# A change to a kernel

A Trainium2 kernel in Tile for eight cores. Each change is traced through the code before it is run; then its result is given, and at the end why.

## The inputs

From the reference program:

~~~python
D_MODEL = 1024
BATCH = 1
SEQ = 512
DEPTH = 1
CHUNK = 64
N_META = 16
HEAD_DIM = 64
N_Q_HEADS = 8
N_KV_HEADS = 2
Q_PER_KV = N_Q_HEADS // N_KV_HEADS
ATTN_WIDTH = N_Q_HEADS * HEAD_DIM
KV_WIDTH = N_KV_HEADS * HEAD_DIM
WINDOW = 128
WINDOW_CHUNKS = WINDOW // CHUNK
LRU_WIDTH = D_MODEL // 2
LRU_BLOCKS = 8
LRU_BLOCK = LRU_WIDTH // LRU_BLOCKS
CONV_WIDTH = 4
LRU_C = 8.0
MIX_WIDTH = ATTN_WIDTH + LRU_WIDTH
IN_WIDTH = ATTN_WIDTH + 2 * KV_WIDTH + 2 * LRU_WIDTH
D_FF = 2816
EPS = 1e-6
ATTN_SCALE = HEAD_DIM ** -0.5
NEG_INF = -1e30
kernel_name = "hymba_rglru_swa_sink_macaron"
_drawn_inputs = setup_float32
def setup_float32(seed: int = 0) -> dict:
    key = jax.random.key(0)
    ks = jax.random.split(key, 26)
    f32 = jnp.float32
    def nrm(k, shape, scale):
        return jax.random.normal(k, shape, f32) * scale
    def gain(k, shape):
        return 1.0 + 0.05 * jax.random.normal(k, shape, f32)
    a0 = jax.random.uniform(ks[14], (DEPTH, LRU_WIDTH), f32, minval=0.9, maxval=0.999)
    sig = a0 ** (1.0 / LRU_C)
    lru_lambda = jnp.log(sig) - jnp.log1p(-sig)
    return {
        "x": nrm(ks[0], (BATCH, SEQ, D_MODEL), 1.0),
        "meta_tokens": nrm(ks[1], (N_META, D_MODEL), 1.0),
        "ffn1_norm": gain(ks[2], (DEPTH, D_MODEL)),
        "ffn1_w_gate": nrm(ks[3], (DEPTH, D_MODEL, D_FF), D_MODEL ** -0.5),
        "ffn1_w_up": nrm(ks[4], (DEPTH, D_MODEL, D_FF), D_MODEL ** -0.5),
        "ffn1_w_down": nrm(ks[5], (DEPTH, D_FF, D_MODEL), D_FF ** -0.5),
        "mix_norm": gain(ks[6], (DEPTH, D_MODEL)),
        "w_in": nrm(ks[7], (DEPTH, D_MODEL, IN_WIDTH), D_MODEL ** -0.5),
        "attn_sinks": nrm(ks[8], (DEPTH, N_Q_HEADS), 1.0),
        "conv_w": nrm(ks[9], (DEPTH, CONV_WIDTH, LRU_WIDTH), CONV_WIDTH ** -0.5),
        "conv_b": nrm(ks[10], (DEPTH, LRU_WIDTH), 0.02),
        "lru_wa": nrm(ks[11], (DEPTH, LRU_BLOCKS, LRU_BLOCK, LRU_BLOCK), LRU_BLOCK ** -0.5),
        "lru_ba": nrm(ks[12], (DEPTH, LRU_BLOCKS, LRU_BLOCK), 0.02),
        "lru_wx": nrm(ks[13], (DEPTH, LRU_BLOCKS, LRU_BLOCK, LRU_BLOCK), LRU_BLOCK ** -0.5),
        "lru_bx": nrm(ks[15], (DEPTH, LRU_BLOCKS, LRU_BLOCK), 0.02),
        "lru_lambda": lru_lambda,
        "attn_out_norm": gain(ks[16], (DEPTH, ATTN_WIDTH)),
        "lru_out_norm": gain(ks[17], (DEPTH, LRU_WIDTH)),
        "w_out": nrm(ks[18], (DEPTH, MIX_WIDTH, D_MODEL), MIX_WIDTH ** -0.5),
        "ffn2_norm": gain(ks[19], (DEPTH, D_MODEL)),
        "ffn2_w_gate": nrm(ks[20], (DEPTH, D_MODEL, D_FF), D_MODEL ** -0.5),
        "ffn2_w_up": nrm(ks[21], (DEPTH, D_MODEL, D_FF), D_MODEL ** -0.5),
        "ffn2_w_down": nrm(ks[22], (DEPTH, D_FF, D_MODEL), D_FF ** -0.5),
        "final_norm": gain(ks[23], (D_MODEL,)),
    }
def setup_float32(seed=0):
    import zlib
    import numpy as np
    out = dict(_drawn_inputs(seed))
    spreads = {}
    factors = {'attn_sinks': 8.0, 'lru_ba': 8.0, 'lru_bx': 8.0, 'ffn2_norm': 3.917}
    for name, (base, spread) in spreads.items():
        noise = np.random.default_rng([zlib.crc32(name.encode()), seed]).standard_normal(out[name].shape)
        drawn = base * np.exp(spread * noise) if base else spread * noise
        out[name] = __import__('jax').numpy.asarray(drawn.astype(out[name].dtype))
    for name, factor in factors.items():
        out[name] = (out[name] * factor).astype(out[name].dtype)
    return out
def setup_inputs():
    return {k: jnp.asarray(v).astype(jnp.bfloat16) for k, v in setup_float32(0).items()}
~~~

## The kernel

This version passes the check below. Parts that the changes do not touch are left out, as marked.

~~~python
import math
from concourse import mybir
import concourse.bass as bass
from concourse.libnrt import PhysicalAddress
from concourse.masks import make_identity
from concourse.kernels.custom_comms.operand import DstId, remote_transfer
from concourse.replica_groups import get_dma_mask_from_physical, logical_to_physical_core_id
BF = mybir.dt.bfloat16
F = mybir.dt.float32
A = mybir.AluOpType
AF = mybir.ActivationFunctionType
AX = mybir.AxisListType
G8 = [list(range(8))]
EPS = 1e-6
FS = (128, 128, 96)
HW = (272, 256)
LN_EXP = "natural_log_exp_and_others"
def input_shard_spec():
    C = ("core_a", "core_b", "hbm")
    return {
        "ffn1_w_gate": (None, None, C),
        "ffn1_w_up": (None, None, C),
        "ffn1_w_down": (None, C, None),
        "ffn2_w_gate": (None, None, C),
        "ffn2_w_up": (None, None, C),
        "ffn2_w_down": (None, C, None),
    }
def kernel(tc, ins, outs):
    nc = tc.nc
    out = outs[0]
    V, S, P, T, Q = nc.vector, nc.scalar, nc.gpsimd, nc.tensor, nc.sync
    x, meta = ins["x"], ins["meta_tokens"]
    with tc.sbuf_pool(name="sb", bufs=1) as sb, \
# ... lines 34 to 36 left out
        with tc.manual_schedule():
            def bank(name, dt=F, n=512):
                return pp.tile([128, n], dt, name=name, tag="b")
            def dep(a, b, why="order"):
                tc.add_manual_dep(a.ins, b.ins.name, mybir.DependencyInfo(mybir.DependencyClass.Sync, mybir.DependencyReason.DATA), reason=why)
            bigs = []
            def big(out_, in_, after=None):
                i = Q.dma_start(out=out_, in_=in_)
                if len(bigs) >= 3:
                    dep(i, bigs[-3])
                if after is not None:
                    dep(i, after)
                bigs.append(i)
                return i
            S.preload_act_table(AF.Silu)
            zer = sb.tile([128, 180], BF, name="zer")
            V.memset(zer[:], 0.0)
            ones = sb.tile([128, 128], BF, name="ones")
            V.memset(ones[:], 1.0)
            hA_ = ph.tile([128, 512], F, name="hA", tag="hA")
            hB_ = ph.tile([128, 512], F, name="hB", tag="hB")
            hT = [t[:, 0:332].rearrange("p (c r) -> p c r", c=4) for t in (hA_, hB_)]
            def hcol(c):
                return hT[c // 4][:, c % 4, :]
            def warm2(n):
                t = bank("wm")
                for _ in range(n):
                    T.matmul(t[:, 0:180], ones[:], zer[:], start=True, stop=True)
            def warm(n, fresh=False, after=None):
                for k in range(n):
                    m = T.matmul(hA_[:, 332:512], ones[:], zer[:], start=fresh, stop=fresh, skip_group_check=True)
                    if after is not None and k == 0:
                        dep(m, after)
            xn = [sb.tile([128, 2, 1024], BF, name=f"xn{i}", tag=f"u{i}") for i in range(2)]
            xb = {3: xn[0][:, 0, :], 2: xn[0][:, 1, :], 1: xn[1][:, 0, :], 0: xn[1][:, 1, :]}
            xv = x[0, :, :].rearrange("(s b t) d -> b s t d", s=8, b=4)
            mn = sb.tile([16, 1024], BF, name="mn")
            par = sb.tile([52, 128], BF, name="par")
            wg1 = sb.tile([128, 8, 352], BF, name="wg1", tag="wg")
            wu1 = sb.tile([128, 8, 352], BF, name="wu1", tag="wu")
            wd1 = sb.tile([128, 3, 1024], BF, name="wd1", tag="wd1")
# ... lines 78 to 89 left out
            ident = sb.tile([128, 128], BF, name="ident")
            make_identity(nc, ident[:])
            epst = sb.tile([128, 1], F, name="epst")
            V.memset(epst[:], EPS)
            ssx = sb.tile([128, 5], F, name="ssx")
            V.memset(ssx[:], 0.0)
            nhalf = sb.tile([128, 5], F, name="nhalf")
            V.memset(nhalf[:], -0.5)
            tiny = sb.tile([128, 1], F, name="tiny")
            V.memset(tiny[:], 1.0 + 1.2e-7)
            den = sb.tile([128, 4], F, name="den")
            ssf = sb.tile([128, 4], F, name="ssf")
            sel16 = sb.tile([128, 16], BF, name="sel16")
            self_ = sb.tile([128, 16], F, name="self_")
            V.tensor_reduce(out=self_[:], in_=ident[:].rearrange("p (r m) -> p m r", r=8), axis=AX.X, op=A.add)
            V.tensor_scalar(out=sel16[:], in0=self_[:], scalar1=0.5, scalar2=None, op0=A.mult)
            selB = sb.tile([128, 2, 32], BF, name="selB")
# ... lines 107 to 109 left out
            gsel = sb.tile([128, 4, 32], F, name="gsel")
            gself = sb.tile([128, 32], F, name="gself")
            V.tensor_reduce(out=gself[:], in_=ident[:].rearrange("p (q m) -> p m q", q=4), axis=AX.X, op=A.add)
            V.tensor_copy(out=gsel[:], in_=gself[:].unsqueeze(1).to_broadcast([128, 4, 32]))
            id2 = sb.tile([128, 64], BF, name="id2")
            V.tensor_tensor(out=id2[:], in0=ident[:, 0:64], in1=ident[:, 64:128], op=A.add)
            sel3 = sb.tile([24, 3], BF, name="sel3")
            sel3f = sb.tile([24, 3], F, name="sel3f")
            V.tensor_reduce(out=sel3f[:], in_=ident[0:24, 0:24].rearrange("p (r m) -> p m r", r=8), axis=AX.X, op=A.add)
            V.tensor_scalar(out=sel3[:], in0=sel3f[:], scalar1=0.5, scalar2=None, op0=A.mult)
            ind = sb.tile([4, 332], BF, name="ind")
            V.tensor_copy(out=ind[:].rearrange("p (b r) -> p b r", b=4), in_=ident[0:4, 0:4].unsqueeze(2).to_broadcast([4, 4, 83]))
            V.memset(den[:], 0.0)
            mtab = sb.tile([128, 8], BF, name="mtab")
            V.memset(mtab[:], 0.0)
            V.memset(mtab[:, 0:1], -1e30 / 128)
            mrow = sb.tile([128, 128], BF, name="mrow")
# ... lines 127 to 129 left out
            xl = sb.tile([120, 1024], BF, name="xl")
            P.memset(xl[64:96, :], 0.0)
            qb = sb.tile([128, 4, 128], BF, name="qb")
            P.memset(qb[:], 0.0)
            oA = [sb.tile([128, 1024], BF, name=f"oA{i}") for i in range(4)]
            xt = sb.tile([128, 4, 86], BF, name="xt")
            P.memset(xt[:, :, 0:3], 0.0)
            b0 = sb.tile([128, 4, 64], F, name="b0")
            P.memset(b0[:], 0.0)
            d0 = sb.tile([128, 4, 9], F, name="d0")
# ... lines 140 to 147 left out
            rx = sb.tile([128, 5], F, name="rx")
            xnT = sb.tile([128, 8, 528], BF, name="xnT")
            g1 = sb.tile([128, 8], F, name="g1")
            def sumsq(col, src, n, eng):
                junk = wk.tile([128, 1024], BF, name="junk", bufs=2)
                if eng is S:
                    S.activation(out=junk[0:n], in_=src, func=AF.Square, accum_out=ssx[0:n, col:col + 1])
                else:
                    V.scalar_tensor_tensor(out=junk[0:n], in0=src, scalar=1.0, in1=src, op0=A.mult, op1=A.mult,
                                           accum_out=ssx[0:n, col:col + 1])
            def rstd(c0, c1):
                P.tensor_scalar(out=rx[:, c0:c1], in0=ssx[:, c0:c1], scalar1=1.0 / 1024, scalar2=EPS, op0=A.mult, op1=A.add)
                P.tensor_tensor(out=rx[:, c0:c1], in0=rx[:, c0:c1], in1=nhalf[:, c0:c1], op=A.pow)
            rbc = sb.tile([128, 528], F, name="rbc")
            def diag(col, n):
                dg = wk.tile([128, 128], BF, name="dg", bufs=5)
                V.tensor_scalar(out=dg[0:n, 0:n], in0=ident[0:n, 0:n], scalar1=rx[0:n, col:col + 1], scalar2=None, op0=A.mult)
                return dg
            def bcast(c0, c1, dgs):
                t = bank("rbc")
                for n, (a0, m, dg) in enumerate(dgs):
                    T.matmul(t[:, a0 - c0:a0 - c0 + m], ones[0:m, :], dg[0:m, 0:m], start=(n == 0), stop=(n == len(dgs) - 1),
                             skip_group_check=True)
                S.copy(out=rbc[:, c0:c1], in_=t[:, 0:c1 - c0])
            def xmm(b):
                ts = []
                for h in range(2):
                    t = bank("xt")
                    for c in range(4):
                        T.matmul(t[:, 128 * c:128 * c + 128], xb[b][:, 512 * h + 128 * c:512 * h + 128 * c + 128], ident[:],
                                 start=(c == 0), stop=(c == 3))
                    ts.append(t)
                return ts
            def xev(b, ts, h, eng):
                c0 = 16 + 128 * (3 - b)
                t = ts[h]
                if eng is V:
                    V.tensor_tensor(out=xnT[:, 4 * h:4 * h + 4, c0:c0 + 128], in0=t[:].rearrange("p (c r) -> p c r", c=4),
                                    in1=g1[:, 4 * h:4 * h + 4].unsqueeze(2).to_broadcast([128, 4, 128]), op=A.mult)
                else:
                    for c in range(4):
                        S.activation(out=xnT[:, 4 * h + c, c0:c0 + 128], in_=t[:, 128 * c:128 * c + 128], func=AF.Copy,
                                     scale=g1[:, 4 * h + c:4 * h + c + 1])
# ... lines 191 to 208 left out
            msel = sb.tile([128, 1], F, name="msel")
            V.tensor_copy(out=msel[:], in_=mtab[:, bass.ds(pid, 1)])
            V.tensor_scalar(out=mrow[:], in0=mrow[:], scalar1=msel[:], scalar2=None, op0=A.mult)
            rsel = sb.tile([120, 83], BF, name="rsel")
# ... lines 213 to 218 left out
            wqs = [sb.tile([128, 4, 512], BF, name=f"wqs{i}", tag=f"u{i}") for i in range(2)]
            wr = sb.tile([128, 8, 1280], BF, name="wr")
# ... lines 221 to 230 left out
            cb = sb.tile([4, 128], BF, name="cb")
            ba = sb.tile([4, 128], BF, name="ba")
            bx = sb.tile([4, 128], BF, name="bx")
# ... lines 234 to 236 left out
            act1 = sb.tile([128, 3, 528], BF, name="act1")
            actm = sb.tile([128, 3, 40], BF, name="actm")
            pm = sb.tile([40, 1024], BF, name="pm")
            pb = [sb.tile([128, 1024], BF, name=f"pb{b}", tag=f"pb{b}") for b in range(4)]
            rm = sb.tile([128, 1024], BF, name="rm")
            rh = sb.tile([24, 1024], BF, name="rh")
            rb = [sb.tile([128, 1024], BF, name=f"rb{b}", tag=f"rb{b}") for b in range(4)]
            rb0 = [sb.tile([128, 512], BF, name=f"rc0{h}", tag=f"rc0{h}") for h in range(2)]
            pb0 = [sb.tile([128, 512], BF, name=f"pc0{h}", tag=f"pc0{h}") for h in range(2)]
            def mm_half(w_, ts, mv, width):
                for k in range(8):
                    for f in range(3):
                        n = FS[f]
                        T.matmul(ts[f][0:n, 0:width], w_[:, k, 128 * f:128 * f + n], mv(k), start=(k == 0), stop=(k == 7),
                                 skip_group_check=True)
            def gsilu(f, gs, c0, width):
                n = FS[f]
                sg = wk.tile([128, 272], F, name="sg", bufs=6)
                V.tensor_tensor(out=sg[0:n, 0:width], in0=gs[f][0:n, 0:width], in1=rbc[0:n, c0:c0 + width], op=A.mult)
                S.activation(out=sg[0:n, 0:width], in_=sg[0:n, 0:width], func=AF.Silu)
                return sg
            def glu(f, sg, us, dst, width):
                n = FS[f]
                V.tensor_tensor(out=dst, in0=us[f][0:n, 0:width], in1=sg[0:n, 0:width], op=A.mult)
            def rcopy(e, dst, src, rs):
                if rs is None:
                    return V.tensor_copy(out=dst, in_=src) if e is V else S.copy(out=dst, in_=src)
                if e is V:
                    return V.tensor_scalar(out=dst, in0=src, scalar1=rs, scalar2=None, op0=A.mult)
                return S.activation(out=dst, in_=src, func=AF.Copy, scale=rs)
            def down(act_ap, wd, m, dst, rs=None):
                for c0, c1, e in ((0, 512, V), (512, 1024, S)):
                    t = bank("dn")
                    for f in range(3):
                        n = FS[f]
                        T.matmul(t[0:m, 0:c1 - c0], act_ap(f)[0:n], wd[0:n, f, c0:c1], start=(f == 0), stop=(f == 2))
                    rcopy(e, dst[0:m, c0:c1], t[0:m, 0:c1 - c0], rs)
            def down_mm(act_ap, wd, c0, c1):
                t = bank("dn")
                for f in range(3):
                    n = FS[f]
                    T.matmul(t[:, 0:c1 - c0], act_ap(f)[0:n], wd[0:n, f, c0:c1], start=(f == 0), stop=(f == 2))
                return t
            def mmf(w_, t, f, mv, width):
                n = FS[f]
                for k in range(8):
                    T.matmul(t[0:n, 0:width], w_[:, k, 128 * f:128 * f + n], mv(k), start=(k == 0), stop=(k == 7))
# ... lines 284 to 287 left out
            dgc = sb.tile([128, 16, 128], BF, name="dgc")
            us = []
            sgs = [gsilu(f, gs, 0, 272) for f in range(3)]
            def glu0(f):
                n = FS[f]
                glu(f, sgs[f], us, act1[0:n, f, 0:272], 272)
                V.tensor_tensor(out=actm[0:n, f, 0:16], in0=act1[0:n, f, 0:16], in1=rbc[0:n, 0:16], op=A.mult)
                V.tensor_tensor(out=actm[0:n, f, 16:40].rearrange("p (s j) -> p s j", s=8),
                                in0=act1[0:n, f, 0:128].rearrange("p (s t) -> p s t", s=8)[:, :, 13:16],
                                in1=rbc[0:n, 0:128].rearrange("p (s t) -> p s t", s=8)[:, :, 13:16], op=A.mult)
# ... lines 298 to 312 left out
            par_sb = sb.tile([128, 52], F, name="par_sb")
# ... lines 314 to 320 left out
            wab = sb.tile([128, 4, 128], BF, name="wab")
            wxb = sb.tile([128, 4, 128], BF, name="wxb")
# ... lines 323 to 327 left out
            def dgcp(i0, i1):
                for i in range(i0, i1):
                    P.tensor_scalar(out=dgc[:, i, :], in0=ident[:], scalar1=par_sb[:, 32 + i:33 + i], scalar2=None, op0=A.mult)
            def wload(w_, nm_):
                wv = ins[nm_][0].rearrange("(b h) i j -> h i b j", h=2)
                for h in range(2):
                    P.dma_start(out=w_[64 * h:64 * h + 64, :, 64 * h:64 * h + 64], in_=wv[h])
# ... lines 335 to 337 left out
            wq = [sb.tile([128, 4, 512], BF, name=f"wq{i}", tag=f"w{i}") for i in range(2)]
            def fold_win(k):
                V.tensor_scalar(out=wr[:, k, :], in0=wr[:, k, :], scalar1=gmix[:, k:k + 1], scalar2=None, op0=A.mult)
            gm8 = sb.tile([128, 8], F, name="gm8")
            V.tensor_scalar(out=gm8[:], in0=gmix, scalar1=0.125, scalar2=None, op0=A.mult)
            def fold_wq(k, e=V):
                if e is S:
                    S.activation(out=wq[k // 4][:, k % 4, :].rearrange("p (j h d) -> p j h d", j=4, h=2),
                                 in_=wqs[k // 4][:, k % 4, :].rearrange("p (h j d) -> p j h d", h=2, j=4),
                                 func=AF.Copy, scale=gm8[:, k:k + 1])
                    return
                V.tensor_scalar(out=wq[k // 4][:, k % 4, :].rearrange("p (j h d) -> p j h d", j=4, h=2),
                                in0=wqs[k // 4][:, k % 4, :].rearrange("p (h j d) -> p j h d", h=2, j=4),
                                scalar1=gmix[:, k:k + 1], scalar2=0.125, op0=A.mult, op1=A.mult)
            wo = sb.tile([128, 8, 1024], BF, name="wo")
            def fold_wo(k):
                g_ = ga[:, k:k + 1] if k < 4 else gl[:, k - 4:k - 3]
                V.tensor_scalar(out=wo[:, k, :], in0=wo[:, k, :], scalar1=g_, scalar2=None, op0=A.mult)
            for k in range(2):
                fold_win(k)
            with tc.collective(replica_groups=G8, shared_outs=[rm[:], rh[:]] + [r[:] for r in rb[1:] + rb0], sems=7) as cc:
                def send1(b):
                    i2 = cc.remote_dma_broadcast_einops(rb[b][:], pb[b][:], remote_sem=cc.sems[2 + b], rearrange="R (S p) f -> S (R p) f")
                    cc.wait_inc(cc.sems[2 + b], i2, acquire=[rb[b][:]])
                def blk(b):
                    return lambda f: act1[:, f, 16 + 128 * (3 - b):144 + 128 * (3 - b)]
                def hsum(b):
                    for c in range(8):
                        src = rb[b][:, 128 * c:128 * c + 128] if b else rb0[c // 4][:, 128 * (c % 4):128 * (c % 4) + 128]
                        T.matmul(hcol(c)[:, 16 * b:16 * b + 16], src, sel16[:],
                                 start=False, stop=(b == 0 and c % 4 == 3), skip_group_check=True)
                gs = []
                mv1 = lambda k: xnT[:, k, 272:528]
# ... lines 371 to 375 left out
                sgs = [gsilu(f, gs, 272, 256) for f in range(3)]
                i0 = cc.remote_dma_broadcast_einops(rm[:], pm[0:16, :], remote_sem=cc.sems[0], repeat="R p f -> S (R p) f")
                i1 = cc.remote_dma_broadcast_einops(rh[:], pm[16:40, :], remote_sem=cc.sems[1], rearrange="R (S p) f -> S (R p) f")
                cc.wait_inc(cc.sems[0], i0, acquire=[rm[:]])
                cc.wait_inc(cc.sems[1], i1, acquire=[rh[:]])
                dgcp(11, 13)
                fold_win(2)
# ... lines 383 to 403 left out
                wg2 = sb.tile([128, 8, 352], BF, name="wg2", tag="wg")
                wu2 = sb.tile([128, 8, 352], BF, name="wu2", tag="wu")
                wd2 = sb.tile([128, 3, 1024], BF, name="wd2", tag="wd2")
# ... lines 407 to 415 left out
                send1(1)
                tb = down_mm(blk(0), wd1, 0, 512)
                rcopy(V, pb0[0][:], tb[:], rx[:, 4:5])
                tb = down_mm(blk(0), wd1, 512, 768)
                rcopy(S, pb0[1][:, 0:256], tb[:, 0:256], rx[:, 4:5])
                tb = down_mm(blk(0), wd1, 768, 1024)
                ev0 = rcopy(S, pb0[1][:, 256:512], tb[:, 0:256], rx[:, 4:5])
                for h in range(2):
                    i2 = cc.remote_dma_broadcast_einops(rb0[h][:], pb0[h][:], remote_sem=cc.sems[(2, 6)[h]], rearrange="R (S p) f -> S (R p) f")
                    cc.wait_inc(cc.sems[(2, 6)[h]], i2, acquire=[rb0[h][:]])
                for i in range(4):
                    big(wo[:, 4 + i, :], ins["w_out"][0, 512 + 128 * i:640 + 128 * i, :], after=ev0)
# ... lines 428 to 439 left out
                snk_b = sb.tile([128, 4], BF, name="snk_b")
                for h in range(2):
                    P.dma_start(out=snk_b[64 * h:64 * h + 64, :], in_=ins["attn_sinks"][0, 4 * h:4 * h + 4].partition_broadcast(64))
                gfin = sb.tile([128, 256], BF, name="gfin")
                for q in range(4):
                    P.dma_start(out=gfin[32 * q:32 * q + 32, :], in_=ins["final_norm"][256 * q:256 * q + 256].partition_broadcast(32))
                sp = sb.tile([128, 4], F, name="sp")
                spm = sb.tile([128, 4], F, name="spm")
# ... lines 448 to 453 left out
            hb = sb.tile([128, 8, 83], BF, name="hb")
            sq = sb.tile([128, 8, 83], BF, name="sq")
            V.tensor_copy(out=hb[:, 0:4, :], in_=hT[0])
            S.copy(out=hb[:, 4:8, :], in_=hT[1])
            V.tensor_tensor(out=sq[:, 0:4, :], in0=hb[:, 0:4, :], in1=hb[:, 0:4, :], op=A.mult)
            S.activation(out=sq[:, 4:8, :], in_=hT[1], func=AF.Square)
            xp = bank("xp")
            xpv = xp[:, 0:332].rearrange("p (b r) -> p b r", b=4)
            def xproj(b):
                for c in range(8):
                    T.matmul(xpv[:, b, :], wr[:, c, 256 + 128 * b:384 + 128 * b], hb[:, c, :],
                             start=(b == 0 and c == 0), stop=(b == 3 and c == 7), skip_group_check=True)
            xproj(0)
            ssb = bank("ssb")
# ... lines 468 to 476 left out
            r1 = sb.tile([128, 83], F, name="r1")
            S.activation(out=r1[:], in_=ssb[:, 0:83], func=AF.Ln, bias=epst[:], scale=1.0 / 1024)
            S.activation(out=r1[:], in_=r1[:], func=AF.Exp, scale=-0.5)
            kt = sb.tile([128, 83], BF, name="kt")
            vt = sb.tile([83, 128], BF, name="vt")
            r1n = sb.tile([83, 1], F, name="r1n")
            r1q = sb.tile([128, 1], F, name="r1q")
            rj = sb.tile([128, 83], F, name="rj")
            kAll = sb.tile([128, 8, 64], BF, name="kAll")
            vAll = sb.tile([64, 8, 128], BF, name="vAll")
            cAll = sb.tile([128, 8, 8], F, name="cAll")
            cs_ = sb.tile([128, 8], F, name="cs_")
            with tc.collective(replica_groups=G8, shared_outs=[kAll[:], vAll[:], cAll[:]], sems=3) as cc:
                V.tensor_tensor(out=xt[:, :, 22:86], in0=xpv[:, :, 0:64], in1=r1[:, 0:64].unsqueeze(1).to_broadcast([128, 4, 64]), op=A.mult)
                gate_i = V.tensor_tensor(out=xt[:, :, 3:22], in0=xpv[:, :, 64:83], in1=r1[:, 64:83].unsqueeze(1).to_broadcast([128, 4, 19]), op=A.mult)
                V.tensor_tensor(out=kt[:], in0=kv[:, 0:83], in1=r1[:], op=A.mult)
                i0 = cc.remote_dma_broadcast_einops(kAll[:], kt[:, 0:64], remote_sem=cc.sems[0], repeat="R p f -> S p R f")
                cc.wait_inc(cc.sems[0], i0, acquire=[kAll[:]])
                V.scalar_tensor_tensor(out=rj[:, 0:64], in0=r1[:, 0:64], scalar=1.0, in1=id2[:], op0=A.mult, op1=A.mult, accum_out=r1q[:])
                V.scalar_tensor_tensor(out=rj[0:83, :], in0=r1[0:83, :], scalar=1.0, in1=ident[0:83, 0:83], op0=A.mult, op1=A.mult, accum_out=r1n[:])
# ... lines 497 to 500 left out
                kpr = sb.tile([128, 64], BF, name="kpr")
                vpr = sb.tile([80, 128], BF, name="vpr")
# ... lines 503 to 508 left out
                for b in range(2):
                    for c in range(8):
                        T.matmul(qpv[:, b, :], wq[c // 4][:, c % 4, 128 * b:128 * b + 128], hb[:, c, 0:64],
                                 start=(b == 0 and c == 0), stop=False, skip_group_check=True)
                xc_p = bank("xc_p")
                xcv = xc_p[:, 0:332].rearrange("p (b r) -> p b r", b=4)
# ... lines 515 to 518 left out
                for b in range(4):
                    for k in range(4):
                        T.matmul(xcv[:, b, :], dgc[:, 4 * k + b, :], xt[:, b, k:k + 83], start=False, stop=(b == 3 and k == 3), skip_group_check=True)
                xc = sb.tile([128, 4, 83], BF, name="xc")
                S.copy(out=xc[:], in_=xcv)
                for b in range(2, 4):
                    for c in range(8):
                        T.matmul(qpv[:, b, :], wq[c // 4][:, c % 4, 128 * b:128 * b + 128], hb[:, c, 0:64],
                                 start=(b == 0 and c == 0), stop=(b == 3 and c == 7), skip_group_check=True)
                for h in range(2):
                    ps = slice(64 * h, 64 * h + 64)
# ... lines 530 to 532 left out
                nm = sb.tile([128, 4], F, name="nm")
                pr = sb.tile([128, 4, 144], BF, name="pr")
                es = sb.tile([128, 4], F, name="es")
# ... lines 536 to 558 left out
                for b in range(4):
                    for c in range(8):
                        T.matmul(gpv[:, b, :], wr[:, c, 768 + 128 * b:896 + 128 * b], hb[:, c, 0:64],
                                 start=(b == 0 and c == 0), stop=(b == 3 and c == 7), skip_group_check=True)
                for i in range(2):
                    V.tensor_reduce(out=nm[:, 2 * i:2 * i + 2], in_=sps[i], axis=AX.X, op=A.max, negate=True)
                tr = sb.tile([128, 4, 83], F, name="tr")
                ti = sb.tile([128, 4, 83], F, name="ti")
                la = sb.tile([128, 4, 83], F, name="la")
                aa = sb.tile([128, 4, 83], F, name="aa")
                e2 = sb.tile([128, 4, 83], F, name="e2")
                uu = sb.tile([128, 4, 83], F, name="uu")
                def pexp(j):
                    S.activation(out=pr[:, j, :], in_=sps[j // 2][:, j % 2, :], func=AF.Exp, bias=nm[:, j:j + 1], scale=r1q[:],
                                 accum_out=den[:, j:j + 1])
# ... lines 574 to 578 left out
                nsnk = sb.tile([128, 4], F, name="nsnk")
# ... lines 580 to 582 left out
                vt_i()
                i1 = cc.remote_dma_broadcast_einops(vAll[:], vt[0:64, :], remote_sem=cc.sems[1], repeat="R p f -> S p R f")
                cc.wait_inc(cc.sems[1], i1, acquire=[vAll[:]])
                warm(18, after=la_i)
                S.activation(out=ti[:], in_=ti[:], func=AF.Ln, bias=1.0)
                S.activation(out=aa[:], in_=la[:], func=AF.Exp)
                V.tensor_tensor(out=e2[:], in0=aa[:], in1=aa[:], op=A.mult)
                S.activation(out=ti[:], in_=ti[:], func=AF.Exp, scale=-1.0)
                pexp(0)
                S.activation(out=e2[:], in_=e2[:], func=AF.Ln, scale=-1.0, bias=tiny[:])
                su_i = S.activation(out=e2[:], in_=e2[:], func=AF.Exp, scale=0.5)
                gt = sb.tile([128, 4, 64], F, name="gt")
                gw = sb.tile([128, 4, 64], F, name="gw")
                V.tensor_tensor(out=gt[:], in0=gpv, in1=r1[:, 0:64].unsqueeze(1).to_broadcast([128, 4, 64]), op=A.mult)
                P.tensor_tensor(out=gw[:], in0=gt[:], in1=gt[:], op=A.mult)
                P.tensor_scalar(out=gw[:], in0=gw[:], scalar1=0.044715, scalar2=1.0, op0=A.mult, op1=A.add)
                P.tensor_tensor(out=gw[:], in0=gw[:], in1=gt[:], op=A.mult)
                ac = sb.tile([128, 4, 64], F, name="ac")
                ao = sb.tile([128, 4, 64], F, name="ao")
                V.tensor_copy(out=b0[:, :, 0:1], in_=aa[:, :, 19:20])
                V.memset(aa[:, :, 0:1], 0.0)
                V.memset(aa[:, :, 19:20], 0.0)
                V.tensor_copy(out=ao[:], in_=aa[:, :, 19:83])
                V.tensor_tensor(out=uu[:], in0=ti[:], in1=xc[:], op=A.mult)
                V.tensor_tensor_scan(out=ac[:].rearrange("p b t -> p (b t)"), data0=ao[:].rearrange("p b t -> p (b t)"),
                                     data1=b0[:].rearrange("p b t -> p (b t)"), initial=0.0, op0=A.mult, op1=A.add)
                V.tensor_tensor(out=uu[:], in0=uu[:], in1=e2[:], op=A.mult)
                d1 = sb.tile([128, 4, 9], F, name="d1")
                hh = sb.tile([128, 4, 83], F, name="hh")
                V.tensor_tensor_scan(out=hh[:].rearrange("p b t -> p (b t)"), data0=aa[:].rearrange("p b t -> p (b t)"),
                                     data1=uu[:].rearrange("p b t -> p (b t)"), initial=0.0, op0=A.mult, op1=A.add)
                V.tensor_copy(out=cs_[:, 0:4].unsqueeze(2), in_=ac[:, :, 63:64])
                cs_i = V.tensor_copy(out=cs_[:, 4:8].unsqueeze(2), in_=hh[:, :, 82:83])
                i0 = cc.remote_dma_broadcast_einops(cAll[:], cs_[:], remote_sem=cc.sems[2], repeat="R p f -> S p R f")
                cc.wait_inc(cc.sems[2], i0, acquire=[cAll[:]])
                big(w2[1][0][:, 4:8, :], w2[1][1][:, 4:8, :], after=cs_i)
                big(wd2[:, 0:2, :], ins["ffn2_w_down"][0, 0:256, :].rearrange("(k p) f -> p k f", p=128), after=cs_i)
                big(wd2[0:96, 2, :], ins["ffn2_w_down"][0, 256:352, :], after=cs_i)
                V.tensor_copy(out=d1[:, :, 0:1], in_=hh[:, :, 15:16])
                V.tensor_copy(out=vpr[0:64, :], in_=vAll[:, bass.ds(pidv, 1), :].rearrange("p o f -> p (o f)"))
                S.activation(out=es[:], in_=es[:], func=AF.Exp)
                warm(22, after=su_i)
                for j in range(1, 4):
                    pexp(j)
                S.activation(out=gw[:], in_=gw[:], func=AF.Exp, scale=-2.0 * math.sqrt(2.0 / math.pi))
                S.activation(out=gw[:], in_=gw[:], func=AF.Ln, bias=1.0)
                S.activation(out=gw[:], in_=gw[:], func=AF.Exp, scale=-1.0)
            V.tensor_tensor(out=den[:], in0=den[:], in1=es[:], op=A.add)
            V.reciprocal(out=den[:], in_=den[:])
            for j in range(4):
                V.tensor_scalar(out=pr[:, j, :], in0=pr[:, j, :], scalar1=den[:, j:j + 1], scalar2=None, op0=A.mult)
            t1 = [bank("t1a", BF, 512), bank("t1b", BF, 512)]
            pt = [sb.tile([80, 512], BF, name=f"pt{a}") for a in range(2)]
            for k in range(6):
                P.tensor_scalar(out=wu2[:, k, :], in0=wu2[:, k, :], scalar1=g2[:, k:k + 1], scalar2=None, op0=A.mult)
            for j in range(4):
                for a in range(2):
                    T.transpose(t1[a][0:80, 128 * j:128 * j + 128], pr[:, j, 64 - 64 * a:144 - 64 * a], ident[:])
            S.copy(out=pt[0][:], in_=t1[0][0:80, :])
            V.tensor_copy(out=d0[:, :, 1:9], in_=cAll[:, :, 0:4].rearrange("p r b -> p b r"))
            V.tensor_copy(out=d1[:, :, 1:9], in_=cAll[:, :, 4:8].rearrange("p r b -> p b r"))
            cc_ = sb.tile([128, 4, 9], F, name="cc_")
            V.tensor_tensor_scan(out=cc_[:].rearrange("p b t -> p (b t)"), data0=d0[:].rearrange("p b t -> p (b t)"),
                                 data1=d1[:].rearrange("p b t -> p (b t)"), initial=0.0, op0=A.mult, op1=A.add)
            car = sb.tile([128, 4], F, name="car")
            V.tensor_copy(out=car[:].unsqueeze(2), in_=cc_[:, :, bass.ds(pid, 1)])
            V.tensor_copy(out=pt[1][:], in_=t1[1][0:80, :])
            yl = sb.tile([128, 4, 64], F, name="yl")
            V.tensor_tensor(out=yl[:], in0=ac[:], in1=car[:].unsqueeze(2).to_broadcast([128, 4, 64]), op=A.mult)
            V.tensor_tensor(out=gt[:], in0=gw[:], in1=gt[:], op=A.mult)
            V.tensor_tensor(out=yl[:], in0=yl[:], in1=hh[:, :, 19:83], op=A.add)
            V.tensor_tensor(out=yl[:], in0=yl[:], in1=gt[:], op=A.mult)
            for k in range(6, 8):
                fold_wo(k)
            warm2(6)
            yp = bank("yp")
            for a, v_ in ((0, vt), (1, vpr)):
                for h in range(2):
                    T.matmul(yp[64 * h:64 * h + 64, 0:256], v_[0:80, 64 * h:64 * h + 64],
                             pt[a][:].rearrange("p (j h q) -> p j h q", j=4, h=2)[:, :, h, :],
                             start=(a == 0), stop=(a == 1), skip_group_check=True)
            ypv = yp[:, 0:256].rearrange("p (j q) -> p j q", j=4)
            sqa = sb.tile([128, 4, 64], BF, name="sqa")
            S.activation(out=sqa[:], in_=ypv, func=AF.Square)
            warm2(6)
            ssa = bank("ssa")
            for j in range(4):
                T.matmul(ssa[:, 0:64], ones[:], sqa[:, j, :], start=(j == 0), stop=(j == 3))
            sql = sb.tile([128, 4, 64], BF, name="sql")
            ra = sb.tile([128, 64], F, name="ra")
            S.activation(out=ra[:], in_=ssa[:, 0:64], func=AF.Ln, bias=epst[:], scale=1.0 / 512)
            S.activation(out=ra[:], in_=ra[:], func=AF.Exp, scale=-0.5)
            S.activation(out=sql[:], in_=yl[:], func=AF.Square)
            ya = sb.tile([128, 4, 64], BF, name="ya")
            V.tensor_tensor(out=ya[:], in0=ypv, in1=ra[:].unsqueeze(1).to_broadcast([128, 4, 64]), op=A.mult)
            def wout(k0, y, last):
                for c in range(8):
                    for k in range(4):
                        T.matmul(hcol(c)[:, 0:64], wo[:, k0 + k, 128 * c:128 * c + 128], y[:, k, :],
                                 start=False, stop=(last and k == 3 and c % 4 == 3), skip_group_check=True)
            warm2(4)
            ssl = bank("ssl")
            for j in range(4):
                T.matmul(ssl[:, 0:64], ones[:], sql[:, j, :], start=(j == 0), stop=(j == 3))
            wout(0, ya, False)
            rl = sb.tile([128, 64], F, name="rl")
            S.activation(out=rl[:], in_=ssl[:, 0:64], func=AF.Ln, bias=epst[:], scale=1.0 / 512)
            S.activation(out=rl[:], in_=rl[:], func=AF.Exp, scale=-0.5)
            yb = sb.tile([128, 4, 64], BF, name="yb")
            V.tensor_tensor(out=yb[:], in0=yl[:], in1=rl[:].unsqueeze(1).to_broadcast([128, 4, 64]), op=A.mult)
            def fold_g2(k):
                V.tensor_scalar(out=wg2[:, k, :], in0=wg2[:, k, :], scalar1=g2[:, k:k + 1], scalar2=None, op0=A.mult)
            for k in range(6):
                fold_g2(k)
            for k in range(6, 8):
                S.activation(out=wu2[:, k, :], in_=wu2[:, k, :], func=AF.Copy, scale=g2[:, k:k + 1])
            wout(4, yb, True)
            RW = ((48, 16), (0, 48))
            h2a = [sb.tile([128, 8, 8, w], BF, name=f"h2a{i}", tag=("u0", "wd1")[i]) for i, (_, w) in enumerate(RW)]
            hi = [sb.tile([128, 8, w], BF, name=f"hi{i}") for i, (_, w) in enumerate(RW)]
            hf = sb.tile([128, 8, 64], BF, name="hf")
            lo = sb.tile([128, 8, 64], BF, name="lo")
            sq2 = sb.tile([128, 8, 64], BF, name="sq2")
            r2 = sb.tile([128, 64], F, name="r2")
            r2A = sb.tile([128, 8, 64], F, name="r2A")
            C0, C1 = slice(0, 4), slice(4, 8)
            S.copy(out=hi[0][:, C0, :], in_=hT[0][:, :, 48:64])
            S.copy(out=hf[:, C0, :], in_=hT[0][:, :, 0:64])
            V.tensor_copy(out=hi[0][:, C1, :], in_=hT[1][:, :, 48:64])
            V.tensor_copy(out=hf[:, C1, :], in_=hT[1][:, :, 0:64])
            S.activation(out=sq2[:, C0, :], in_=hf[:, C0, :], func=AF.Square)
            S.activation(out=sq2[:, C1, :], in_=hf[:, C1, :], func=AF.Square)
            for i, cs in enumerate((C0, C1)):
                V.tensor_tensor(out=lo[:, cs, :], in0=hT[i][:, :, 0:64], in1=hf[:, cs, :], op=A.subtract)
            V.tensor_copy(out=hi[1][:], in_=hf[:, :, 0:48])
            for k in range(6, 8):
                fold_g2(k)
            ss2 = bank("ss2")
            for c in range(8):
                T.matmul(ss2[:, 0:64], ones[:], sq2[:, c, :], start=(c == 0), stop=(c == 7))
            S.activation(out=r2[:], in_=ss2[:, 0:64], func=AF.Ln, bias=epst[:], scale=1.0 / 1024)
            S.activation(out=r2[:], in_=r2[:], func=AF.Exp, scale=-0.5)
            rc = [sb.tile([128, 1024], BF, name=f"rc{b}", tag=f"rb{b}") for b in range(4)]
            pc = [sb.tile([128, 1024], BF, name=f"pc{b}", tag=f"pb{b}") for b in range(4)]
            rc0 = [sb.tile([128, 512], BF, name=f"rc0{h}", tag=f"rc0{h}") for h in range(2)]
            pc0 = [sb.tile([128, 512], BF, name=f"pc0{h}", tag=f"pc0{h}") for h in range(2)]
            act2 = sb.tile([128, 3, 512], BF, name="act2")
            rf = sb.tile([128, 4], F, name="rf")
            ot = [sb.tile([128, 256], BF, name=f"ot{g}") for g in range(4)]
            S.preload_act_table(AF.Silu)
            with tc.collective(replica_groups=G8, shared_outs=[h[:] for h in h2a] + [r2A[:]] + [r[:] for r in rc[1:] + rc0] + [o[:] for o in oA], sems=13) as cc:
                def sendh(i):
                    i0 = cc.remote_dma_broadcast_einops(h2a[i][:], hi[i][:], remote_sem=cc.sems[i], repeat="R p c f -> S p R c f")
                    cc.wait_inc(cc.sems[i], i0, acquire=[h2a[i][:]])
                sendh(0)
                i0 = cc.remote_dma_broadcast_einops(r2A[:], r2[:], remote_sem=cc.sems[10], repeat="R p f -> S p R f")
                cc.wait_inc(cc.sems[10], i0, acquire=[r2A[:]])
                sendh(1)
                fpA = ph.tile([128, 512], F, name="fpA", tag="hA")
                fpB = ph.tile([128, 512], F, name="fpB", tag="hB")
                fps = [fpB[:, 256:512], fpB[:, 0:256], fpA[:, 256:512], fpA[:, 0:256]]
                P0 = (0, 0, 0, 16)
                def resid(b, v):
                    r0 = 16 * b - P0[b]
                    for cp in range(2):
                        for q in range(4):
                            T.matmul(fps[b][32 * q:32 * q + 32, 128 * cp:128 * cp + 128], v[:, 2 * q + cp, r0:r0 + 32], ident[:],
                                     start=(b % 2 == 1 and v is hf and cp == 0), stop=False, skip_group_check=True)
                for b in (3, 2, 1, 0):
                    resid(b, hf)
                resid(3, lo)
                resid(2, lo)
                def mv2(i):
                    return lambda k: h2a[i][:, :, k, :].rearrange("p s (b t) -> p b s t", t=16)
                def send2(b):
                    i2 = cc.remote_dma_broadcast_einops(rc[b][:], pc[b][:], remote_sem=cc.sems[2 + b], rearrange="R (S p) f -> S (R p) f")
                    cc.wait_inc(cc.sems[2 + b], i2, acquire=[rc[b][:]])
                def blk2(b):
                    return lambda f: act2[:, f, 128 * ((b + 1) % 4):128 * ((b + 1) % 4) + 128]
                def fsum(b):
                    for q in range(4):
                        src = rc[b][:, 256 * q:256 * q + 256] if b else rc0[q // 2][:, 256 * (q % 2):256 * (q % 2) + 256]
                        T.matmul(fps[b][32 * q:32 * q + 32, :], selB[:, P0[b] // 16, :], src,
                                 start=False, stop=(b % 2 == 0), skip_group_check=True)
                def fsq(n):
                    junk = wk.tile([128, 256], BF, name="fjunk")
                    S.activation(out=junk[:], in_=fps[n], func=AF.Square, accum_out=ssf[:, n:n + 1])
                def final(n):
                    ft = wk.tile([128, 256], F, name="ft")
                    V.tensor_tensor(out=ft[:], in0=fps[n], in1=gfin[:], op=A.mult)
                    t = bank("fs")
                    T.matmul(t[:, 0:1], gsel[:].rearrange("p a m -> p (a m)"), ssf[:, n:n + 1], start=True, stop=True)
                    S.activation(out=rf[:, n:n + 1], in_=t[:, 0:1], func=AF.Ln, bias=epst[:], scale=1.0 / 1024)
                    S.activation(out=rf[:, n:n + 1], in_=rf[:, n:n + 1], func=AF.Exp, scale=-0.5)
                    return V.tensor_scalar(out=ot[n][:], in0=ft[:], scalar1=rf[:, n:n + 1], scalar2=None, op0=A.mult)
                ov = out[0, :, :].rearrange("(r b t) f -> b r t f", r=8, b=4)
                def gather(bs, engines, stores):
                    for arm in tc.SwitchCoreId(engines):
                        rank = arm.logical % 8
                        root = logical_to_physical_core_id(arm.logical - rank, arm.node_id_4, trn_type="TRN2")
                        to = PhysicalAddress.from_phys(root, node_id=arm.node_id_4)
                        mask = get_dma_mask_from_physical(arm.pa.phys, root)
                        eng = [e for e in range(16) if mask >> e & 1][:8]
                        for b in bs:
                            p0 = P0[b]
                            cc.remote_dma_fused([
                                remote_transfer(dst_ids=[DstId(rid=to.rid, pnc=to.pnc)],
                                                dma_engine_mask=sum(1 << e for e in eng[2 * q:2 * q + 2]),
                                                remote_sem=cc.sems[6 + b].sem,
                                                src=ot[b][32 * q + p0:32 * q + p0 + 16, :],
                                                dst=oA[b][16 * rank:16 * rank + 16, 256 * q:256 * q + 256])
                                for q in range(4)], local_sem=cc.sems[11])
                            if rank == 0:
                                cc.wait_inc(cc.sems[6 + b], 64, acquire=[oA[b][:]])
                        if rank == 0:
                            for b in stores:
                                Q.dma_start(out=ov[b], in_=oA[b][:])
                def gate2(f, i, gs):
                    n = FS[f]
                    r0, w = RW[i]
                    rv = r2A[0:n, :, r0:r0 + w].rearrange("p s (b t) -> p b s t", t=16)
                    v4 = lambda t: t.rearrange("p (b s t) -> p b s t", s=8, t=16)
                    sg = wk.tile([128, 384], F, name="sg2", bufs=6)
                    o = sg[0:n, 0:8 * w]
                    V.tensor_tensor(out=v4(o), in0=v4(gs[f][0:n, 0:8 * w]), in1=rv, op=A.mult)
                    S.activation(out=o, in_=o, func=AF.Silu)
                    P.tensor_tensor(out=v4(o), in0=v4(o), in1=rv, op=A.mult)
                    return sg
                def up2(f, i, us, sg, cols):
                    n = FS[f]
                    for a, e in cols:
                        V.tensor_tensor(out=act2[0:n, f, 128 * i + a:128 * i + e], in0=us[f][0:n, a:e], in1=sg[0:n, a:e], op=A.mult)
                gs, us, sgs = [], [], []
                for f in range(3):
                    gs.append(bank("g2p"))
                    mmf(wg2, gs[f], f, mv2(0), 128)
                    sgs.append(gate2(f, 0, gs))
                for f in range(3):
                    us.append(bank("u2p"))
                    mmf(wu2, us[f], f, mv2(0), 128)
                    up2(f, 0, us, sgs[f], [(0, 128)])
                gs, us, sgs = [], [], []
                resid(1, lo)
                resid(0, lo)
                for f in range(3):
                    gs.append(bank("g2p"))
                    mmf(wg2, gs[f], f, mv2(1), 384)
                    sgs.append(gate2(f, 1, gs))
                down(blk2(3), wd2, 128, pc[3])
                S.preload_act_table_set(LN_EXP)
                send2(3)
                for f in range(3):
                    us.append(bank("u2p"))
                    mmf(wu2, us[f], f, mv2(1), 384)
                    up2(f, 1, us, sgs[f], [(0, 384)] if f < 2 else [(256, 384), (128, 256), (0, 128)])
                    if f == 1:
                        fsum(3)
                        fsq(3)
                final(3)
                gather([3], [mybir.EngineType.Pool], [])
                down(blk2(2), wd2, 128, pc[2])
                send2(2)
                down(blk2(1), wd2, 128, pc[1])
                send2(1)
                tb = down_mm(blk2(0), wd2, 0, 512)
                V.tensor_copy(out=pc0[0][:], in_=tb[:])
                tb = down_mm(blk2(0), wd2, 512, 768)
                S.copy(out=pc0[1][:, 0:256], in_=tb[:, 0:256])
                fsum(2)
                tb = down_mm(blk2(0), wd2, 768, 1024)
                S.copy(out=pc0[1][:, 256:512], in_=tb[:, 0:256])
                for h in range(2):
                    i2 = cc.remote_dma_broadcast_einops(rc0[h][:], pc0[h][:], remote_sem=cc.sems[(2, 12)[h]], rearrange="R (S p) f -> S (R p) f")
                    cc.wait_inc(cc.sems[(2, 12)[h]], i2, acquire=[rc0[h][:]])
                fsq(2)
                final(2)
                fsum(1)
                fsq(1)
                final(1)
                fsum(0)
                fsq(0)
                final(0)
                gather([2, 1, 0], [mybir.EngineType.Pool, mybir.EngineType.SP], [3, 2, 1, 0])
                cc.wait_inc(cc.sems[11], 32, acquire_for_writing=[o[:] for o in ot])
~~~

## The check

Each version is built for the chip and then run in the instruction-level simulator with its race detector on. The run must end, and the outputs must be finite and agree with the reference within bounds. A version can fail by a data race, a semaphore race, a deadlock, NaN or inf, wrong values, a read of memory that it has not written, or a refusal by the build. The simulator fills memory that was never written with NaN and refuses most reads of bytes that still belong to an earlier tile. Tile gives a tile its slot at its first write; tiles of one tag take their slots in the order in which the code first writes them, while other ready work may be reordered; a deadlock over slots is found when the kernel is built. The race detector takes semaphore waits and drains, with what follows from them, as order. Queue order serves between TensorE's matmuls and transposes, except in the row-tile case below; on another engine it does not order a compute instruction's write after an earlier compute instruction's read, whatever the distance. It also counts as data races, when nothing orders them, two engines on one PSUM bank and 32-partition quadrant, reads included; two matmuls from different row tiles of one tiling mode into one bank and quadrant; and two Pool instructions in which different Q7 cores both read or both write the same 16 partitions, the cores being counted from each operand's start partition. A wait on an engine's compute instruction covers its earlier compute instructions. Most reads of SBUF or PSUM bytes last written under another tensor's name are refused, padding included.

## Change 1, to the kernel above

~~~diff
--- before.py
+++ after.py
@@ -785,6 +785,9 @@
                         eng = [e for e in range(16) if mask >> e & 1][:8]
                         for b in bs:
                             p0 = P0[b]
+                            if rank == 0:
+                                cc.wait_inc(cc.sems[6 + b], 56, acquire=[oA[b][:]])
+                                continue
                             cc.remote_dma_fused([
                                 remote_transfer(dst_ids=[DstId(rid=to.rid, pnc=to.pnc)],
                                                 dma_engine_mask=sum(1 << e for e in eng[2 * q:2 * q + 2]),
@@ -792,11 +795,14 @@
                                                 src=ot[b][32 * q + p0:32 * q + p0 + 16, :],
                                                 dst=oA[b][16 * rank:16 * rank + 16, 256 * q:256 * q + 256])
                                 for q in range(4)], local_sem=cc.sems[11])
-                            if rank == 0:
-                                cc.wait_inc(cc.sems[6 + b], 64, acquire=[oA[b][:]])
                         if rank == 0:
                             for b in stores:
-                                Q.dma_start(out=ov[b], in_=oA[b][:])
+                                st = Q.dma_start(out=ov[b][1:8], in_=oA[b][16:128, :])
+                                if b == 3:
+                                    dep(st, last)
+                                for q in range(4):
+                                    Q.dma_start(out=out[0, 16 * b:16 * b + 16, 256 * q:256 * q + 256],
+                                                in_=ot[b][32 * q + P0[b]:32 * q + P0[b] + 16, :])
                 def gate2(f, i, gs):
                     n = FS[f]
                     r0, w = RW[i]
@@ -850,7 +856,7 @@
                 S.copy(out=pc0[1][:, 0:256], in_=tb[:, 0:256])
                 fsum(2)
                 tb = down_mm(blk2(0), wd2, 768, 1024)
-                S.copy(out=pc0[1][:, 256:512], in_=tb[:, 0:256])
+                last = S.copy(out=pc0[1][:, 256:512], in_=tb[:, 0:256])
                 for h in range(2):
                     i2 = cc.remote_dma_broadcast_einops(rc0[h][:], pc0[h][:], remote_sem=cc.sems[(2, 12)[h]], rearrange="R (S p) f -> S (R p) f")
                     cc.wait_inc(cc.sems[(2, 12)[h]], i2, acquire=[rc0[h][:]])
~~~

### Trace

1. The diff, hunk by hunk.
   - Hunk 1, in `gather`: on rank 0 the loop over `bs` now does `cc.wait_inc(cc.sems[6 + b], 56, acquire=[oA[b][:]])` and then `continue`. It touches `sems[6..9]`, `oA[b]`, and, by skipping it, the fused send with its `local_sem=cc.sems[11]`.
   - Hunk 2, in `gather`: the old wait for 64 goes. The store becomes `ov[b][1:8]` from `oA[b][16:128, :]`, plus four SP DMAs per block from `ot[b]` straight to `out`. For `b == 3` there is a manual dependency on `last`.
   - Hunk 3: `last` names the ScalarE copy into `pc0[1][:, 256:512]`.

2. Is 56 the right remote count? The fused send has four transfers (`for q in range(4)`), each with the mask of `eng[2 * q:2 * q + 2]`, two engines. The passing wait for 64 over eight senders gives 8 per sender, which is 4 × 2 × 1. With rank 0 silent, seven senders give 7 × 8 = 56. All of them must have posted before 56 is reached, so no partial set can satisfy the wait. The number is right.

3. Do the rows match? Rank r's transfers fill `oA[b][16 * rank:16 * rank + 16, ...]`, so ranks 1 to 7 fill partitions 16 to 127. Rows 0 to 15 are now unwritten by the sends. The store reads `oA[b][16:128, :]`, 112 rows of 1024, into `ov[b][1:8]`, 7 × 16 rows of 1024. The unwritten rows are not read.

4. Do the four direct stores hit rank 0's rows? `ov` comes from `"(r b t) f -> b r t f"` with b = 4 and t = 16, so r = 0, block b is rows 16b to 16b+15. For b = 0, q = 0: `ot[0][16:32, :]` to `out[0, 0:16, 0:256]`. For b = 2, q = 1: `ot[2][32:48, :]` to rows 32:48, columns 256:512. For b = 3, q = 3: `ot[3][96:112, :]` to rows 48:64, columns 768:1024. `P0 = (0, 0, 0, 16)` is indexed as `P0[b]`, so the 16 belongs to b = 3, not b = 0; the examples need correcting in the next step.

5. Correction: b = 0 reads `ot[0][0:16, :]`, and b = 3, q = 3 reads partitions 96 + 16 = 112 to 128. These are the same slices as the removed self-transfer's `src=ot[b][32 * q + p0:32 * q + p0 + 16, :]`, and the columns equal its `dst` columns. The regions of `out` are disjoint from `ov[b][1:8]`. SBUF to HBM in one dtype from SP is legal; the Trainium skill's DMA page ties cast and accumulate to GpSimd, and these plain stores do neither.

6. Are `ot[b]` values ready? `final(n)` writes `ot[n]` by `V.tensor_scalar(out=ot[n][:], ...)`, and all four finals stand before the second `gather`. Tile sees the write and the DMA read under the same tile name, and orders them. Nothing writes `ot` later.

7. Is `last` bound when used? The first call is `gather([3], ..., [])`: its store list is empty, so `dep(st, last)` is not reached. The second call, with `[3, 2, 1, 0]`, stands after `last = S.copy(...)`. The dependency makes SP wait for a ScalarE copy that waits only on its matmuls, none of which needs the stores. No cycle there.

8. What waits go with the skipped send? The send's other effect is `local_sem=cc.sems[11]`. The code closes with `cc.wait_inc(cc.sems[11], 32, acquire_for_writing=[o[:] for o in ot])`, outside the arms and outside any test of rank. By the count of step 2, each fused send adds 8 locally; b = 3, 2, 1, 0 give 4 × 8 = 32. On ranks 1 to 7 this still holds.

9. Rank 0 by hand: the first `gather` takes b = 3, waits for 56, continues: `sems[11]` = 0. The second takes b = 2, 1, 0, with three waits and three `continue`s: `sems[11]` = 0. Does another instruction feed it? In the collective, `sems[0]`, `[1]`, `[10]`, `[2..5]` and `[12]` belong to broadcasts and `[6..9]` to the gather's remote side; `local_sem=cc.sems[11]` occurs only in the skipped call. The direct stores carry no `cc.sems[11]`. Other ranks' sends raise `sems[6 + b]` remotely, and their local one on themselves. So rank 0 waits for 32 at a count of 0, for ever.

10. Weighing: data placement, remote count, ordering and the new stores all hold. The final wait on rank 0 lost all four of its increments, while its threshold stays 32. This happens on every schedule. The forecast is that seven cores can pass that wait and core 0 cannot, so the run does not end: a hang.

Verdict before the run: it deadlocks (chance of passing: 3 in 100).

### Result

The version deadlocked.

~~~text
concourse.bass_interp.DeadlockException: Deadlock detected!
 Core 0 deadlocked waiting for Sem96 (barrier_Pool_Activation_PE_DVE_SP_gather), sem=3 is_ge 4 in instruction I-12916
 Core 0 deadlocked waiting for Sem97 (barrier_Pool_Activation_PE_DVE_SP_release), sem=0 is_ge 1 in instruction I-12910
~~~

## Trying a fix

Step 9 found it: rank 0 skips every send with `local_sem=cc.sems[11]`, so the announced 32 never comes. Core 0's end barrier (Sem96) likely stands at 3 of 4 because one engine holds on that count; Sem97 at 0 is the release that follows the barrier.

~~~diff
--- before.py
+++ after.py
@@ -804,4 +804,6 @@
                                     Q.dma_start(out=out[0, 16 * b:16 * b + 16, 256 * q:256 * q + 256],
                                                 in_=ot[b][32 * q + P0[b]:32 * q + P0[b] + 16, :])
+                        elif stores:
+                            cc.wait_inc(cc.sems[11], 32, acquire_for_writing=[o[:] for o in ot])
                 def gate2(f, i, gs):
                     n = FS[f]
@@ -870,3 +872,2 @@
                 final(0)
                 gather([2, 1, 0], [mybir.EngineType.Pool, mybir.EngineType.SP], [3, 2, 1, 0])
-                cc.wait_inc(cc.sems[11], 32, acquire_for_writing=[o[:] for o in ot])
~~~

Only ranks 1 to 7 now announce 32 on `sems[11]`, in the second switch, after their four sends of 8. Rank 0's arm announces none there, and the join pads it to 32, so the end wait can be met. The remote 56 stays. The risks are how the join pads a slot fed by DMAs from both switches, and a second fault in the `last` dependency inside an arm. A pass is more likely than not. Chance of passing: 77 in 100.

The patched version passed the check.

The patched version passed, which confirms that the announcement of 32 on a core that sends nothing was the fault; it was not run on a chip. It cures the fault: ranks 1 to 7 keep their count, and the change keeps its direct stores and its 56. Both hunks ran together, so neither is proven alone.

## Why change 1 failed

The deciding rule: by default `cc.wait_inc` executes nothing where it stands, but every announced count is waited for at the end of a Tile kernel. Before the change rank 0 also sent to itself, which met that count on core 0. A chip would likely hang too (not run): the Trainium skill's page on debugging hangs lists an unsatisfiable semaphore wait as a usual cause.

The trace in hindsight. Step 9 decided it, and every line of that collective is printed. Its "waits for 56, continues" and "three waits", and step 10's "pass that wait", treat the call as a wait where it stands. The call holds no engine: the 56 is waited for by the stores that read `oA[b]`, and the closing count at the kernel's end. Step 7's "waits only on its matmuls" is too narrow: `pc0[1]` takes tag `pc01`, whose earlier tile `pb0[1]` a first-collective send reads; still no cycle. Step 4's b = 0 and b = 3 slices were false and step 5 corrects them: `ot[0][0:16, :]` and `ot[3][112:128, :]`. The patched version keeps the 56 count, the direct stores and `dep(st, last)`, so the check accepts those.

To carry over. When a change drops one core's send, recount every semaphore that send fed, its `local_sem` as well as its `remote_sem`. Check that each count still announced on that core can arrive before the kernel's end.
